# A change to a kernel

A Trainium2 kernel in raw Bass. Each change is traced through the code before it is run; then its result is given, and at the end why.

## The inputs

From the reference program:

~~~python
D_MODEL = 1024
BATCH = 1
SEQ = 256
DEPTH = 1
N_HEADS = 8
HEAD_DIM = 64
ATTN_WIDTH = N_HEADS * HEAD_DIM
ROPE_THETA = 10000.0
MOBA_BLOCK = 256
MOBA_TOPK = 3
Q_CHUNK = 64
SSM_GROUP_SIZE = 16
SSM_GROUPS = 32
SSM_WIDTH = SSM_GROUPS * SSM_GROUP_SIZE
SSM_STATE = 64
DT_MIN = 0.001
DT_MAX = 0.1
IN_WIDTH = SSM_WIDTH + 3 * ATTN_WIDTH + 2 * D_MODEL
N_EXPERTS = 32
TOP_K = 4
D_FF = D_MODEL
SWIGLU_ALPHA = 1.702
SWIGLU_LIMIT = 7.0
MOE_BLOCK = 128
NORM_EPS = 1e-6
NEG_INF = -1e30
DEPTH_2 = 2
NEG_INF_2 = -1e30
TINY = 1e-30
D_FF_2 = 2816
Q_BLOCK = 128
MLA_HEADS = 8
MLA_NOPE = 64
MLA_ROPE = 32
MLA_V = 64
MLA_Q_LORA = 256
MLA_KV_LORA = 128
GLA_HEADS = 4
GLA_DK = 64
GLA_DV = 128
GLA_GATE_RANK = 16
GLA_GATE_TAU = 16.0
GLA_CHUNK = 64
NSA_HEADS = 16
NSA_KV_GROUPS = 4
NSA_HEAD_DIM = 64
NSA_CMP_LEN = 32
NSA_CMP_STRIDE = 16
NSA_CMP_HIDDEN = 128
NSA_SEL_LEN = 64
NSA_TOP_N = 16
NSA_WINDOW = 512
NSA_Q_BLOCK = 64
NSA_FORCE_SCORE = 1e4
HY_IN = sum(HY_SPLITS)
def setup_inputs(seed=0):
    out = dict(first_inputs(seed))
    for name, value in second_inputs(seed + 1).items():
        if name != "x":
            out[name + "_2"] = value
    return out
def setup_inputs(seed=0):
    import zlib
    import numpy as np
    out = dict(_drawn_inputs(seed))
    spreads = {}
    factors = {'ffn_post_g': 3.179,
     'ssm_lam_re': 200.0,
     'b_gate': 8.0,
     'b_up': 8.0,
     'b_down': 8.0,
     'ffn_norm_2': 3.745,
     'mix_norm_2': 3.271,
     'mla_q_norm_2': 8.0,
     'mla_kv_norm_2': 8.0,
     'gla_b_a_2': 3.35,
     'gla_out_norm_2': 7.688,
     'nsa_pos_k_2': 21.42,
     'final_norm_2': 22.846,
     'nsa_pos_v_2': 23.142,
     'ssm_c_re': 4.657}
    for name, (base, spread) in spreads.items():
        noise = np.random.default_rng([zlib.crc32(name.encode()), seed]).standard_normal(out[name].shape)
        drawn = base * np.exp(spread * noise) if base else spread * noise
        out[name] = jnp.asarray(drawn.astype(out[name].dtype))
    for name, factor in factors.items():
        out[name] = (out[name] * factor).astype(out[name].dtype)
    return out
~~~

## The kernel

This version passes the check below. Parts that the changes do not touch are left out, as marked.

~~~python
from contextlib import ExitStack
import numpy as np
import concourse.bass as bass
from concourse import mybir
F32 = mybir.dt.float32
F32R = mybir.dt.float32r
BF16 = mybir.dt.bfloat16
I32 = mybir.dt.int32
ALU = mybir.AluOpType
ACT = mybir.ActivationFunctionType
AX_X = mybir.AxisListType.X
P = 128
S = 256
TT = S // P
D = 1024
KT = D // P
# ... lines 17 to 21 left out
DFF = 1024
# ... lines 23 to 26 left out
STEP_WIDTH = 2 * STEP_GATE + STEP_TILES * D
MOE_SLOTS = 64
MOE_STEPS = 2
MOE_COLS = 512
MOE_PIECE = 4096
# ... lines 32 to 49 left out
HEADS, HD = 8, 64
# ... lines 51 to 90 left out
SIGNALS = """small_loaded step_dve step_act step_pool
 cond_loaded x_loaded cond_sig cond_ready ada_ready ada_rows ada_landed1 ada_landed2 qkv_landed qkv_half gcol_ready gcol_done wide_ready wide_read
# ... lines 93 to 100 left out
 moe_bias moe_head
# ... lines 102 to 116 left out
    def wait(self, at=None):
# ... lines 118 to 125 left out
class Batch:
    def __init__(self, q, k, v, out, low=None, first=True, last=True, gate=None, cmp=None):
        self.q, self.k, self.v, self.out, self.low, self.first, self.last, self.gate, self.cmp = q, k, v, out, low, first, last, gate, cmp
# ... lines 129 to 181 left out
    before = list(order)
# ... lines 183 to 236 left out
    it = k["plan"][f"ada{j}"]
# ... lines 238 to 247 left out
    it = k["plan"][f"step{i}"]
# ... lines 249 to 257 left out
        it, at = k["plan"]["ada2"], 2 * ADA_GROUP
    else:
        it = k["plan"][f"tail{g}"]
        at = it.at
        dve.wait_ge(it.sem, it.landed)
    r, bank = k["ada_r"][:, g, :], k["ps"][(4, 0, 1)[g]]
    bias, gain = (k["ring"][it.slot][:, at + i * 512:at + (i + 1) * 512] for i in range(2))
    dve.wait_ge(s["ada_ready"], 3 + KT * g)
    vs.mark(dve.tensor_tensor(r, bank, bias, ALU.add))
    vs.wait()
    plus, times = (((64, 128), None), (None, (0, 64)), ((0, 64), (64, 128)))[g]
    if plus:
        lo, hi = plus
        vs.mark(dve.scalar_tensor_tensor(out=r[lo:hi, :], in0=r[lo:hi, :], scalar=1.0, in1=gain[lo:hi, :], op0=ALU.add, op1=ALU.mult))
    if times:
        lo, hi = times
        vs.mark(dve.tensor_tensor(r[lo:hi, :], r[lo:hi, :], gain[lo:hi, :], ALU.mult))
    vs.wait()
    dve.drain().then_inc(s["ada_rows"], 1)
def ada_columns_tensor(k, pe):
    s = k["sig"]
    pe.wait_ge(s["ada_rows"], 1)
    for c in range(4):
        mm = pe.matmul(k["ps"][6][:, 4 * c:4 * c + 4], k["ada_r"][:, 0, c * P:(c + 1) * P], con(k, "ident")[:, 0:P:32], start=True, stop=True)
    mm.then_inc(s["gcol_ready"], 1)
def ada_columns_vector(k, dve):
    s = k["sig"]
    dve.wait_ge(s["gcol_ready"], 1)
    dve.tensor_copy(k["gcol"][:, :], k["ps"][6][:, 0:16]).then_inc(s["gcol_done"], 1)
def modulation(k, kt):
    at = 4 * (kt % 4) + kt // 4
# ... lines 289 to 295 stand in the diff
    pe.wait_ge(s["ada_rows"], g + 2)
    if i == 1:
        pe.wait_ge(s["wide_read"], 1)
    sel = con(k, "ident")[:, 32 * c:32 * c + 1].to_broadcast([P, P])
    pe.matmul(k["ps"][wide_bank(i)][:, :], sel, k["ada_r"][:, g + 1, :], start=True, stop=True).then_inc(s["wide_ready"], 1)
def ada_wide_scalar(k, act, i):
    s = k["sig"]
    g, c = WIDE_ROWS[i]
    at = (2 + 2 * g) * D + c * 512
    act.wait_ge(s["wide_ready"], i + 1)
    act.activation(k["rows"][:, at:at + 512], k["ps"][wide_bank(i)][:, :], ACT.Copy).then_inc(s["wide_read"], 1)
def angles_vector(k, dve):
    s = k["sig"]
    vs = k["vs"]
    vs.mark(dve.tensor_copy(k["posf"][:, :], k["posi"][:, :]))
    vs.wait()
    ang, turns, tmp = k["rope"][:, 0, :], k["rope"][:, 1, :], k["rope"][:, 2, :]
    for name, col, freq, w in ANGLES:
        lo, hi = ANGLE_AT[name]
        vs.mark(dve.tensor_scalar(ang[:, lo:hi], con(k, freq), k["posf"][:, col:col + 1], None, ALU.mult))
    vs.wait()
    reduce_angle(dve, vs, ang, turns)
    fold_quarter(dve, vs, ang, tmp, turns)
    dve.drain().then_inc(s["angles_ready"], 1)
def reduce_angle(dve, vs, ang, turns):
    vs.mark(dve.tensor_scalar(turns, ang, 1.0 / TWO_PI, ROUND, ALU.mult, ALU.add))
# ... lines 322 to 341 left out
def norm_stats_scalar(k, act, i):
    s = k["sig"]
    for t in range(TT):
        act.wait_ge(s["x_ready"], 2 * i + t + 1)
        act.activation(k["xn"][:, t, :], k["x"][:, t, :], ACT.Square, accum_out=k["ss"][:, t:t + 1]).then_inc(s["sumsq"], 1)
# ... lines 347 to 350 left out
def stream_squares_scalar(k, act, i):
    s = k["sig"]
    for t in range(TT):
        act.wait_ge(s["x_ready"], stream_at(i) + 3 + t)
        act.activation(k["xn"][:, t, :], k["x"][:, t, :], ACT.Square, accum_out=k["ss"][:, t:t + 1]).then_inc(s["sumsq"], 1)
    act.wait_ge(s["meansq"], i + 1)
    act.activation(k["ss"][:, 2:4], k["ss"][:, 2:4], ACT.Sqrt).then_inc(s["root"], 1)
def token_scale_vector(k, dve, i, squared=False):
    s, vs = k["sig"], k["vs"]
    dve.wait_ge(s["sumsq"], 2 * i + 2)
    dve.tensor_scalar(k["ss"][:, 2:4], k["ss"][:, 0:2], 1.0 / D, EPS, ALU.mult, ALU.add).then_inc(s["meansq"], 1)
# ... lines 362 to 418 left out
def norm_rows_vector(k, dve, i):
# ... lines 420 to 422 left out
    dve.tensor_scalar(k["ss"][:, 2:4], k["ss"][:, 0:2], 1.0 / D, EPS, ALU.mult, ALU.add).then_inc(s["meansq"], 1)
# ... lines 424 to 426 left out
    for t in range(TT):
        dve.tensor_scalar(k["xn"][:, t, :], k["x"][:, t, :], k["ss"][:, 4 + t:5 + t], None, ALU.mult).then_inc(s["xn_ready"], 1)
# ... lines 429 to 446 left out
def norm_turn_tensor(k, pe, i):
    s = k["sig"]
    pe.wait_ge(s["xn_ready"], 2 * i + 2)
    for b in range(4):
        for kk in range(2):
            for t in range(TT):
                kt = 2 * b + kk
                mm = pe.transpose(k["ps"][b][:, (kk * 2 + t) * P:(kk * 2 + t + 1) * P], k["xn"][:, t, kt * P:(kt + 1) * P], con(k, "ident"))
# ... lines 455 to 462 left out
        it = k["plan"][names[j]]
# ... lines 464 to 513 left out
    it = k["plan"][e.names[j]]
# ... lines 515 to 556 left out
    it = k["plan"]["w_u"]
# ... lines 558 to 686 left out
def angles_of(k, q):
    if q == 1:
        scratch = k["rows"][:, 0:2 * D]
# ... lines 690 to 768 left out
def ssm_tensor(k, pe):
    s = k["sig"]
    it = k["plan"]["ssm_b"]
# ... lines 772 to 799 left out
        it = k["plan"][f"qkv{2 * j + half}"]
# ... lines 801 to 814 left out
    for j in range(SSM_TILES):
# ... lines 816 to 821 left out
        if 11 <= j < 13:
            ada_wide_tensor(k, pe, j - 11)
        ada_step_tensor(k, pe, j)
    outputs(SSM_TILES // SSM_Q - 1)
    it = k["plan"]["w_glu"]
# ... lines 827 to 855 left out
def rows_turn_tensor(k, pe, jobs):
    s = k["sig"]
    pe.wait_ge(s["rows_dve"], 2)
    pe.wait_ge(s["wide_read"], 2)
# ... lines 860 to 909 left out
def out_bank(k, u, single):
    return k["ps"][6] if single else k["ps"][6 + u.pair % 2]
def attend_tensor(k, pe, batches, out_free=None, between=None, after=None, fill=None, single=False):
    s = k["sig"]
    fill = fill or {}
    mask, ident = k["mask_b"][:, 0, :], k["mask_b"][:, 1, :]
    def masks(u, banks):
        ends = [[banks[side][:, lo + keys - P:lo + keys] for side in range(2)] for lo, keys in ((0, P), (P, S))]
        if u.q(0, 0).shape[0] == HD:
            for end in ends:
                for half in range(2):
                    for side in range(2):
                        rows = slice(HD * side, HD * (side + 1))
                        mm = pe.matmul(end[side][:, HD * half:HD * (half + 1)], k["mask_h"][rows, half, :], ident[rows, rows], start=False, stop=True, skip_group_check=True)
# ... lines 924 to 942 left out
    def weigh(u):
        pe.wait_ge(s["pT_copied"], u.n + 1)
        if single and u.pair - u.first_pair >= 1:
            pe.wait_ge(s["o_copied"], u.pair)
        elif u.first and u.pair - u.first_pair >= 2:
# ... lines 948 to 950 left out
        elif u.first and out_free is not None:
            pe.wait_ge(*out_free)
        o = out_bank(k, u, single)
        end = u.last and u.cmp is None
        for side in range(2):
            pe.matmul(o[HD * side:HD * (side + 1), 0:S], u.v(side, 0), k["probT"][:, u.n % 2, side, 0:S], start=u.first, stop=False)
# ... lines 957 to 966 left out
    for n, u in enumerate(batches):
        if n + 2 < len(batches):
            if ("score", n + 2) in fill:
                fill["score", n + 2]()
            score(batches[n + 2])
        if ("turn", n) in fill:
            fill["turn", n]()
# ... lines 974 to 976 left out
        if after is not None and n in after:
            after[n]()
    if "weigh" in fill:
        fill["weigh"]()
    weigh(batches[-1])
def attend_vector(k, dve, batches, ending=None, fill=None, between=None):
# ... lines 983 to 1011 left out
    for n, u in enumerate(batches):
        normalise(u)
        if fill is not None and n in fill:
            fill[n]()
# ... lines 1016 to 1025 left out
def attend_scalar(k, act, batches, ending=None, single=False):
# ... lines 1027 to 1040 left out
    def out(u):
        act.wait_ge(s["o_ready"], u.pair + 1)
        act.activation(u.out, out_bank(k, u, single)[:, 0:S], ACT.Copy).then_inc(s["o_copied"], 1)
# ... lines 1044 to 1071 left out
def nsa_batches(k):
    out = []
    for h in range(0, NSA_H, 2):
        g, at = h // (NSA_H // NSA_G), 3 * h
        for br, (kT, v) in enumerate(((k["ksT"], k["nkv"]), (k["kwT"], k["nwv"]))):
            quad = 32 * (h // 2 % 4)
            out.append(Batch(
# ... lines 1079 to 1081 left out
                out=k["cat_hi"][:, h // 2, :], low=k["cat_lo"][:, h // 2, :], first=br == 0, last=br == 1,
# ... lines 1083 to 1104 left out
        it = k["plan"][f"merge0_{p}"]
        act.wait_ge(it.sem, it.landed)
    else:
        it = k["plan"][merge_item(p)]
# ... lines 1109 to 1118 left out
def rows_split_high(k, act, name, rows):
    act.activation(k[name + "_hi"][:, :, :], rows, ACT.Copy).then_inc(k["sig"]["in_w_hi"], 1)
def rows_split_low(k, dve, name, rows):
    s = k["sig"]
    dve.wait_ge(s["in_w_hi"], MERGE_AT[name])
    low_part(dve, k[name + "_lo"][:, :, :], rows, k[name + "_hi"][:, :, :]).then_inc(s["in_w_lo"], 1)
# ... lines 1125 to 1135 left out
def merge_part_tensor(k, pe, p):
    s = k["sig"]
    i, r = divmod(p, 3)
    rows = "m" if r < 2 else ("ys", "ya")[i % 2]
    if r == 0 and i >= 2:
        pe.wait_ge(s["merged"], 2 * i - 2)
    if p == 9:
        pe.wait_ge(s["heads_T_act"], 4)
        pe.wait_ge(s["heads_T_dve"], 4)
    if p == 2:
        pe.wait_ge(s["o_copied"], 4)
    merge_split_ready(k, pe, "hT" if r < 2 else rows)
    merge_split_ready(k, pe, p)
    hi, lo = merge_high(k, p), merge_low(k, p)
    for kk in range(4):
        kt = 4 * (r % 2) + kk if r < 2 else kk
        w = [part[:, kk * 512:(kk + 1) * 512] for part in (hi, lo)]
        for t in range(TT):
            if p < 2 and t == 0:
                if p == 1:
                    pe.matmul(k["ps"][merge_bank(0, 0, 0)][:, :], k["m_hi"][:, kt, 0:P], w[1], start=False, stop=kk == 3)
                continue
            h = [k[f"{rows}_{part}"][:, kt, t * P:(t + 1) * P] for part in ("hi", "lo")]
            mm = split_product(pe, k["ps"][merge_bank(i, r // 2, t)][:, :], h, w, kt == 0, kk == 3 and r > 0)
    mm.then_inc(s["merge_ready"], 1)
def first_gate_tensor(k, pe, p, rows, low):
    s = k["sig"]
    pe.wait_ge(s["in_w_hi"], MERGE_AT[p])
    if rows == "m_lo":
        pe.wait_ge(s["in_w_lo"], MERGE_AT["hT"])
# ... lines 1166 to 1172 stand in the diff
def first_gate_fill(k, pe):
    def lows():
        for p in range(2):
            first_gate_tensor(k, pe, p, "m_lo", False)
    return {
        ("turn", 0): lambda: first_gate_tensor(k, pe, 0, "m_hi", False),
        ("score", 3): lambda: first_gate_tensor(k, pe, 1, "m_hi", False),
        ("turn", 3): lows,
        "weigh": lambda: first_gate_tensor(k, pe, 0, "m_hi", True)}
def merge_turn_tensor(k, pe, c):
    s = k["sig"]
    pe.wait_ge(s["merged"], 4 * c + 4)
    for b in range(2):
        for kk in range(2):
            for t in range(TT):
                lo = (4 * c + 2 * b + kk) * P
                mm = pe.transpose(k["ps"][b][:, (2 * kk + t) * P:(2 * kk + t + 1) * P], k["xn"][:, t, lo:lo + P], con(k, "ident"))
        mm.then_inc(s["heads_T"], 1)
def merge_turned_scalar(k, act, c):
    s = k["sig"]
    for b in range(2):
        act.wait_ge(s["heads_T"], 4 + 2 * c + b + 1)
        for kk in range(2):
            ins = act.activation(cat_part(k, 0, 4 * c + 2 * b + kk), k["ps"][b][:, kk * S:(kk + 1) * S], ACT.Copy)
        ins.then_inc(s["heads_T_act"], 1)
# ... lines 1198 to 1212 left out
def merge_gated_vector(k, dve, i):
# ... lines 1214 to 1216 left out
    for t in range(TT):
        dve.wait_ge(s["merge_sig"], 2 * i + t + 1)
        m, branch = k["msig"][:, t, :], k["ps"][merge_bank(i, 1, t)][:, :]
        row = k["xn"][:, t, c * 512:(c + 1) * 512]
# ... lines 1221 to 1326 left out
        it = k["plan"][name]
# ... lines 1328 to 1375 left out
def post_norm_vector(k, dve, src, done, base, row):
    s, vs = k["sig"], k["vs"]
    def gained(u):
        half, t = divmod(u, 2)
        dve.wait_ge(done, u + 1)
        g = k["rows"][:, row * D + half * 512:row * D + (half + 1) * 512]
        vs.mark(dve.tensor_tensor(k["xn"][:, t, half * 512:(half + 1) * 512], src(half, t), g, ALU.mult))
    for u in range(3):
        gained(u)
    dve.wait_ge(done, 4)
    vs.mark(dve.tensor_tensor(k["ss"][:, 0:2], k["ss4"][:, :, 0], k["ss4"][:, :, 1], ALU.add))
    vs.wait()
    dve.tensor_scalar(k["ss"][:, 2:4], k["ss"][:, 0:2], 1.0 / D, EPS, ALU.mult, ALU.add).then_inc(s["post_mean"], 1)
    gained(3)
    dve.wait_ge(s["post_root"], base + 1)
    vs.mark(dve.reciprocal(k["ss"][:, 4:6], k["ss"][:, 2:4]))
    vs.wait()
    for t in range(TT):
        dve.scalar_tensor_tensor(out=k["x"][:, t, :], in0=k["xn"][:, t, :], scalar=k["ss"][:, 4 + t:5 + t], in1=k["x"][:, t, :], op0=ALU.mult, op1=ALU.add).then_inc(s["x_ready"], 1)
def moe_norm_scalar(k, act):
    s = k["sig"]
    for u in range(4):
        t, half = divmod(u, 2)
        act.wait_ge(s["moe_done"], u + 1)
        act.activation(k["junk"][:, :], k["total"][:, t, half * 512:(half + 1) * 512], ACT.Square, accum_out=k["ss4"][:, t, half:half + 1]).then_inc(s["post_square"], 1)
        act.wait_ge(s["post_square"], 4 + u + 1)
    act.wait_ge(s["post_mean"], 2)
    act.activation(k["ss"][:, 2:4], k["ss"][:, 2:4], ACT.Sqrt).then_inc(s["post_root"], 1)
def moe_norm_vector(k, dve):
    s, vs = k["sig"], k["vs"]
    def cols(half):
        return slice(half * 512, (half + 1) * 512)
    def gained(t, half):
        dve.wait_ge(s["moe_done"], 2 * t + half + 1)
# ... lines 1410 to 1415 stand in the diff
    vs.mark(dve.tensor_tensor(k["ss"][:, 0:2], k["ss4"][:, :, 0], k["ss4"][:, :, 1], ALU.add))
    vs.wait()
    dve.tensor_scalar(k["ss"][:, 2:4], k["ss"][:, 0:2], 1.0 / D, EPS, ALU.mult, ALU.add).then_inc(s["post_mean"], 1)
    gained(0, 1)
    dve.wait_ge(s["post_root"], 2)
    vs.mark(dve.reciprocal(k["ss"][:, 4:6], k["ss"][:, 2:4]))
    vs.wait()
    added(0, 0)
    added(1, 0)
    gained(1, 1)
    vs.wait()
    added(0, 1)
    added(1, 1)
class Unit:
    def __init__(self, n, p, at, width):
        self.n, self.p, self.at, self.width, self.light = n, p, at, width, width == 32
        self.first = self.last = None
class Event:
    def __init__(self, v, unit, i):
        self.v, self.unit, self.i = v, unit, i
        self.gate_parts = ((0, 2), (1, 3)) if unit.light else ((2 * i,), (2 * i + 1,))
        self.down_parts = (4, 5) if unit.light else (4 + i,)
        self.turn_at = self.down_at = v + 1
        self.begins, self.ends = i == 0, unit.light or i == 1
MOE_SECOND = 2
# ... lines 1441 to 1461 left out
def moe_plan():
    units, events, plan = [], [], []
    for a in range(MOE_SWEEPS):
        new, done = len(units), len(events)
        for p, kind in enumerate(MOE_KINDS):
# ... lines 1467 to 1471 left out
            for u, i in order:
                e = Event(len(events), u, i)
                u.first, u.last = e.v if e.begins else u.first, e.v
# ... lines 1475 to 1486 left out
def moe_stream():
# ... lines 1488 to 1497 left out
    first = [piece for piece in out if piece[:2] == (0, 0)]
    return first + [piece for piece in out if piece not in first], last
# ... lines 1500 to 1548 left out
def router_stats_scalar(k, act):
    s = k["sig"]
    for t in range(TT):
        act.wait_ge(s["x_ready"], 2 + t + 1)
        act.activation(k["xn"][:, t, :], k["x"][:, t, :], ACT.Square, accum_out=k["ss"][:, t:t + 1]).then_inc(s["sumsq"], 1)
# ... lines 1554 to 1560 left out
def router_stats_vector(k, dve):
# ... lines 1562 to 1572 left out
    dve.tensor_scalar(k["ss"][:, 2:4], k["ss"][:, 0:2], 1.0 / D, EPS, ALU.mult, ALU.add).then_inc(s["meansq"], 1)
# ... lines 1574 to 1578 left out
def first_slots_vector(k, dve):
    u = MOE_PLAN[0].units[0]
    for t in range(TT):
        ins = dve.tensor_scalar(k["ones"][:, t, 0:MOE_SLOTS], con(k, "time", u.at, u.at + MOE_SLOTS), k["place"][:, t, FIRST_EXPERT:FIRST_EXPERT + 1],
                                k["ss"][:, 4 + t:5 + t], ALU.is_equal, ALU.mult)
    ins.then_inc(k["sig"]["moe_ones"], 1)
def router_tensor(k, pe):
    s = k["sig"]
    for t in range(TT):
        pe.wait_ge(s["x_ready"], 2 + t + 1)
        if t == 1:
            pe.wait_ge(s["gcol_done"], 4)
        for b in range(2):
            for kk in range(4):
                kt = 4 * b + kk
                mm = pe.transpose(k["ps"][2 * t + b][:, kk * P:(kk + 1) * P], k["x"][:, t, kt * P:(kt + 1) * P], con(k, "ident"))
            mm.then_inc(s["xT_ready"], 1)
    pe.wait_ge(s["gcol_done"], 3)
    for t in range(TT):
        pe.wait_ge(s["hT_act"], 2 + t + 1)
        pe.wait_ge(s["hT_dve"], 2 + t + 1)
        for kt in range(KT):
            c = kt % 4
            mm = pe.matmul(k["ps"][4 + t][32 * c:32 * c + 32, 0:P], k["wr"][:, kt * E:(kt + 1) * E], k["hT"][:, kt, t * P:(t + 1) * P], start=kt < 4, stop=kt >= 4)
        mm.then_inc(s["router_pe"], 1)
    for t in range(TT):
# ... lines 1605 to 1610 stand in the diff
        pe.matmul(bank[:, 2 * E:3 * E], k["one_row"][:, :], k["chosen"][:, t, :], start=t == 0, stop=t == TT - 1)
    for t in range(TT):
        for j in range(3):
            mm = pe.matmul(k["ps"][7][j * E:(j + 1) * E, 0:1], k["chosen"][:, t, :], k["one_row"][:, 0:1], start=t == 0, stop=t == TT - 1)
    mm.then_inc(s["router_pe"], 1)
    bank = k["ps"][5]
    pe.matmul(bank[:, 0:E], con(k, "before"), k["chosen"][:, 0, :], start=True, stop=True)
    pe.matmul(bank[:, E:2 * E], con(k, "before"), k["chosen"][:, 1, :], start=True, stop=False)
    pe.matmul(bank[:, E:2 * E], k["one_row"][:, :], k["chosen"][:, 0, :], start=False, stop=True).then_inc(s["router_pe"], 1)
    pe.wait_ge(s["router_dve"], ROUTER_DVE["keys_ready"])
    pe.matmul(k["ps"][7][0:1, E:2 * E], con(k, "expert")[0:E, :], k["perm"][0:E, :], start=True, stop=True)
# ... lines 1622 to 1627 stand in the diff
            mm = pe.transpose(k["ps"][3][0:E, (2 * kind + t) * P:(2 * kind + t + 1) * P], rows[:, t, :], con(k, "ident"))
    mm.then_inc(s["router_pe"], 1)
def sort_sums_tensor(k, pe):
    s = k["sig"]
    pe.wait_ge(s["router_dve"], ROUTER_DVE["weights_T_done"])
    for kind in range(2):
        for t in range(TT):
            mm = pe.matmul(k["ps"][2][:, (2 * kind + t) * E:(2 * kind + t + 1) * E], k["wT"][0:E, kind, t * P:(t + 1) * P], k["perm"][0:E, :], start=True, stop=True)
    mm.then_inc(s["router_pe"], 1)
def bias_tensor(k, pe):
    s = k["sig"]
    pe.wait_ge(s["bias_loaded"], 64)
    for t in range(TT):
        for half in range(2):
            mm = pe.matmul(k["ps"][6 - 2 * t + half][:, :], k["wT"][0:E, 1, t * P:(t + 1) * P], k["b_down"][0:E, half * 512:(half + 1) * 512], start=True, stop=True)
        mm.then_inc(s["y_init"], 1)
def router_vector(k, dve):
    s, vs = k["sig"], k["vs"]
    dve.wait_ge(s["router_pe"], ROUTER_PE["router_ready"])
    lg = k["logits"]
    dve.wait_ge(s["gcol_done"], 4)
    vs.wait()
    for t in range(TT):
        vs.mark(dve.scalar_tensor_tensor(out=lg[:, t, :], in0=k["ps"][6][:, t * E:(t + 1) * E], scalar=k["ss"][:, 4 + t:5 + t], in1=k["router_c"][:, :], op0=ALU.mult, op1=ALU.add))
    vs.wait()
# ... lines 1653 to 1683 left out
        vs.mark(dve.scalar_tensor_tensor(out=k["place"][:, t, :], in0=k["ps"][5][:, t * E:(t + 1) * E], scalar=1.0, in1=k["chosen"][:, t, :], op0=ALU.add, op1=ALU.mult))
# ... lines 1685 to 1687 left out
    vs.mark(dve.tensor_scalar(k["place"][:, :, :], k["place"][:, :, :], 1.0, None, ALU.subtract))
# ... lines 1689 to 1711 left out
def bias_split_vector(k, dve):
# ... lines 1713 to 1715 left out
    b, r, parts = k["b_gu"], k["b_rest"], k["b_parts"]
# ... lines 1717 to 1725 left out
    dve.tensor_copy(parts[hi, :], r[hi, :]).then_inc(s["moe_bias"], 1)
# ... lines 1727 to 1812 left out
def moe_tensor(k, pe, sweep, part="whole"):
    s = k["sig"]
    plan = MOE_PLAN[sweep]
    def gate_up(e, between):
# ... lines 1817 to 1836 left out
        if v == 0:
            pe.wait_ge(s["moe_bias"], 1)
# ... lines 1839 to 1848 left out
    def down(e):
# ... lines 1850 to 1857 left out
        for f in range(4):
# ... lines 1859 to 1864 left out
            for c, piece in enumerate(w):
                lo = j * P + (32 * (2 * c + h) if u.light else MOE_SLOTS * h)
                hid = k["moe_hT"][v % 4][:, lo:lo + u.width]
                for half in range(2):
                    at = f * D + half * 512
# ... lines 1870 to 2018 left out
def moe_scalar(k, act, sweep, part="whole", ends=False):
# ... lines 2020 to 2022 left out
    def gathered(g):
        q = max(g - 1, 0)
        lo, hi = gather_columns(g)
        if q >= 2:
            act.wait_ge(s["moe_gu"], units[2 * (q - 1)].first)
# ... lines 2028 to 2077 left out
def moe_ahead(k, sp, n):
    a, p, j = MOE_STREAM[n]
    sp.dma_start(k["pieces"][n][:, :], k["src"]["moe"][MOE_PIECES * FIRST_EXPERT + j, :, :]).then_inc(k["moe_landed"][n], 16)
# ... lines 2081 to 2120 left out
def ffn_tensor(k, pe, q, nxt=None):
# ... lines 2122 to 2167 left out
    def down(m):
# ... lines 2169 to 2174 left out
        def product(ff, t, half):
            acts = [ffn_acts(k, part, m)[:, ff, t * P:(t + 1) * P] for part in ("act_hi", "act_lo")]
            at = ff * D + half * 512
# ... lines 2178 to 2264 left out
    it = k["plan"][f"ffn{q}_{m}"]
# ... lines 2266 to 2324 left out
def final_vector(k, dve):
    s, vs = k["sig"], k["vs"]
    dve.wait_ge(s["late_loaded"], 48)
    def gained(u):
# ... lines 2329 to 2331 left out
        vs.mark(dve.tensor_tensor(k["xn"][:, t, cols], k["x"][:, t, cols], k["final_row"][:, cols], ALU.mult))
    def mean(t):
# ... lines 2334 to 2336 left out
        dve.tensor_scalar(k["ss"][:, 2 + t:3 + t], k["ss"][:, t:t + 1], 1.0 / D, EPS, ALU.mult, ALU.add).then_inc(s["meansq"], 1)
    def finish(t):
# ... lines 2339 to 2341 left out
        dve.tensor_scalar(k["xn"][:, t, :], k["xn"][:, t, :], k["ss"][:, 4 + t:5 + t], None, ALU.mult).then_inc(s["xn_ready"], 1)
# ... lines 2343 to 2415 left out
    it = k["plan"]["lora"]
# ... lines 2417 to 2460 left out
def mla_turn_jobs(k):
    jobs, reads = [], []
    for b in range(4):
        for rows, dst in ((k["mq"], k["mqT"][0:MLA_QK, 2 * b:2 * b + 2, :].rearrange("p a b -> p (a b)")), (k["mk"], k["mkT"][b][0:MLA_QK, :])):
            jobs.append([(rows[:, t, h * MLA_QK:(h + 1) * MLA_QK], MLA_QK, ((h - 2 * b) * 2 + t) * P) for h in (2 * b, 2 * b + 1) for t in range(TT)])
            reads.append((dst, MLA_QK, 2 * S, *([MLA_QK ** -0.5] if rows is k["mq"] else [])))
# ... lines 2467 to 2672 left out
def nsa_query_rows(k, eng, steps, t, done, tmp):
    cos, sin = angle(k, k["cos"], f"b{t}"), angle(k, k["sin"], f"b{t}")
    rope_rotate(eng, steps, k["xn"][:, t, :].rearrange("p (h x) -> p h x", h=NSA_H), k["nq"][:, t, :].rearrange("p (h x) -> p h x", h=NSA_H),
                NSA_H, HD // 2, cos, sin, tmp)
    eng.drain().then_inc(done, 1)
def nsa_key_rows(k, eng, steps, t, w, done, tmp):
    cos, sin = angle(k, k["cos"], f"b{t}"), angle(k, k["sin"], f"b{t}")
    kd = k["kd"][:, t, w, :, :, :]
    rows = (k["nkv"], k["nwv"])[w]
    rope_rotate(eng, steps, kd[:, :, 0, :], rows[:, t, 0:NSA_G * HD].rearrange("p (h x) -> p h x", h=NSA_G), NSA_G, HD // 2, cos, sin, tmp)
# ... lines 2683 to 2689 left out
def nsa_turn_jobs(k):
# ... lines 2691 to 2696 left out
    four(lambda c, t: k["xn"][:, t, c * P:(c + 1) * P], k["nqT"], 8, HD ** -0.5)
# ... lines 2698 to 2702 left out
    it = k["plan"]["nsa_c"]
# ... lines 2704 to 2850 left out
def program(nc, src, out):
    ctx = ExitStack()
    with ctx:
# ... lines 2854 to 2863 left out
        def place(stack, name, shape, dt=F32):
            t = stack.enter_context(nc.sbuf_tensor(name, shape, dt))
            k[name] = t
            return t
        a = ExitStack()
        front = [place(a, f"piece{i}", [P, MOE_PIECE]) for i in (3, 5, 6, 7, 4)]
        place(a, "b_parts", [P, 4 * DFF // 2], BF16)
# ... lines 2871 to 2881 left out
        behind = place(ctx, "behind_ring", [P, 5 * MOE_PIECE + DFF - 3 * SLOT])
        place(ctx, "x", [P, TT, D])
# ... lines 2884 to 2892 left out
        place(ctx, "xn", [P, TT, D])
# ... lines 2894 to 2937 left out
        place(one, "rows", [P, 6 * D])
        k["qk"] = k["rows"][:, 0:2 * D].rearrange("p (t d) -> p t d", t=TT)
# ... lines 2940 to 2957 left out
        place(a, "table", [P, 4, 2, SSM_Q, S])
        place(a, "ssm_r", [P, 2, 2, 2, S])
        a.close()
        tables = [k["table"][:, q, :, :, :].rearrange("p a b c -> p (a b c)") for q in range(4)]
        k["tmp_dve_mix"], k["tmp_pool"] = (tables[q].rearrange("p (a b) -> p a b", a=4) for q in range(2))
        k["ssm_sig"] = tables[2][:, 0:1024].rearrange("p (a b) -> p a b", a=2)
        a = ExitStack()
        merge_rooms.append(place(a, "merge_room2", [P, 2048], F32R)[:, :])
        place(a, "ya_lo", [P, 4, S], F32R)
        merge_rooms.append(place(a, "merge_room3", [P, 2048], F32R)[:, :])
        place(a, "ys_hi", [P, 4, S], F32R)
        a.close()
        k["merge_rooms"] = merge_rooms
        a = ExitStack()
        place(a, "qkT", [P, 8, S])
        place(a, "yaT", [P, 4, S])
        place(a, "prob", [P, 2, 2, 3 * P])
        place(a, "probT", [P, 2, 2, 3 * P])
        place(a, "msig", [P, 2, 512])
        place(a, "cat0", [P, 2, 4, S], F32R)
        place(a, "ya_hi", [P, 4, S], F32R)
        k["qT"], k["kT"] = k["qkT"][:, 0:4, :], k["qkT"][:, 4:8, :]
        a.close()
        mix.close()
        first = dict(k)
# ... lines 2983 to 2990 stand in the diff
        k["b_down"] = k["xeT"][:, 1, :, :].rearrange("p a b -> p (a b)")
        for name in ("logits", "wexp", "chosen", "place", "over", "level"):
            place(moe, name, [P, TT, E])
        place(moe, "wr", [P, KT * E])
        k["moe_hT"] = [work[:, 1280:1536], work[:, 1536:1792], k["moe_hT_2"][:, :], k["wr"][:, :]]
        place(moe, "cum", [P, TT * E])
        place(moe, "router_c", [P, E])
        place(moe, "top8", [P, TT, 8])
        for name in ("keys", "perm", "most"):
            place(moe, name, [P, E])
        place(moe, "perm_b", [P, E], BF16)
        place(moe, "counts", [P, 4])
        place(moe, "order", [P, E], I32)
        place(moe, "crowded", [P, 1], I32)
        k["moe_gate"], k["moe_sg"], k["moe_up"] = work[:, 0:256], work[:, 256:512], work[:, 512:768]
        k["junk_row"] = work[:, 0:1024]
        k["moe_h"] = work[:, 768:1280].rearrange("p (a b) -> p a b", a=2)
        k["y_sb"], k["shareT"] = work[:, 1792:2304], work[:, 2304:2560]
        k["lgT"] = work[:, 512:768]
        k["wT"] = k["y_sb"].rearrange("p (a b) -> p a b", a=2)
        k["pieces"] = over_mix + [front[0], front[4]] + front[1:4] + [over_rows]
        k["total"] = k["hT"][:, :, :].rearrange("p a b -> p (a b)").rearrange("p (t d) -> p t d", t=TT)
        moe.close()
        one.close()
        k["ring"] = first["ring"] = ring
        first.update({n: k[n] for n in ("b_down", "b_gu", "b_rest", "b_parts", "logits", "wexp", "wT", "chosen", "place", "over", "level", "cum", "top8", "keys", "wr", "router_c", "lgT",
# ... lines 3017 to 3057 left out
        second["rsig"], second["rsig2"] = k["xn"][:, :, 0:512], k["xn"][:, :, 512:1024]
# ... lines 3059 to 3077 left out
        f = first
# ... lines 3079 to 3084 left out
            gain["mix", q] = k["params"][:, lo + q * KT:lo + (q + 1) * KT]
        moba, mla, nsa = moba_batches(f), mla_batches(second), nsa_batches(third)
        qk_jobs = [[(k["xn"][:, t, (2 * b + c) * P:(2 * b + c + 1) * P], P, (2 * c + t) * P) for c in range(2) for t in range(TT)] for b in range(4)]
        qk_reads = [(f["qkT"][:, 2 * b:2 * b + 2, :].rearrange("p a b -> p (a b)"), P, 2 * S, *([HD ** -0.5] if b < 2 else [])) for b in range(4)]
        qkv_dst = [f["qk"][:, :, 0:512], f["qk"][:, :, 512:1024], f["v"]]
        mix_bank = lambda half, t: k["ps"][4 + 2 * half + t][:, :]
        @block.sync
        def _(sp):
            def stream(items):
                for it in items:
                    if it.free is not None:
                        sp.wait_ge(*it.free)
                    name, i = it.src
                    if isinstance(it, Part):
                        sp.dma_start(k["ring"][it.slot][:, it.at:it.at + it.width], src[name][i, :, it.lo:it.lo + it.width]).then_inc(it.sem, 16)
                        continue
                    sp.dma_start(k["ring"][it.slot][:, 0:it.width], src[name][i, :, 0:it.width]).then_inc(k["landed"][it.slot], 16)
            s = k["sig"]
            sp.dma_start(f["cond"][:, 2 * KT:3 * KT], src["c"]).then_inc(s["cond_loaded"], 16)
            sp.dma_start(k["posi"][:, :], src["pos"]).then_inc(s["small_loaded"], 16)
            sp.dma_start(k["consts"][:, :], src["consts"]).then_inc(s["small_loaded"], 16)
            sp.dma_start(k["params"][:, :], src["params"]).then_inc(s["small_loaded"], 16)
            sp.dma_start(k["x"][:, :, :], src["x"].rearrange("o (t p) d -> p (o t) d", p=P)).then_inc(s["x_loaded"], 16)
            stream(before)
            sp.wait_ge(s["merge_ready"], 12)
            for j in range(3):
# ... lines 3111 to 3120 stand in the diff
            sp.dma_start(f["b_down"][0:E, :], src["b_down"]).then_inc(s["bias_loaded"], 16)
            sweeps_sync(f, sp)
            stream(after)
            sp.wait_ge(s["out_ready"], 12)
            sp.dma_start(k["final_row"][:, :], src["final_norm"]).then_inc(s["late_loaded"], 16)
            for t in range(TT):
                sp.wait_ge(k["sig"]["xn_ready"], 2 * 8 + t + 1)
                sp.dma_start(out.rearrange("o (t p) d -> p (o t) d", p=P)[:, t, :], k["xn"][:, t, :]).then_inc(k["sig"]["stored"], 16)
            sp.wait_ge(k["sig"]["stored"], 16 * TT)
        @block.scalar
        def _(act):
            s = k["sig"]
            for each in (k, f, second, third):
                each["acs"] = Steps(act, s["step_act"]) if each is k else k["acs"]
            cond_scalar(f, act)
            act.wait_ge(s["small_loaded"], 48)
            ssm_prep_scalar(f, act, 0)
            act.wait_ge(s["x_loaded"], 16)
            act.drain().then_inc(s["x_ready"], 2)
            norm_stats_scalar(k, act, 0)
            ssm_prep_scalar(f, act, 1)
            ssm_turns_scalar(f, act, 0)
            angles_scalar(f, act)
            ssm_turns_scalar(f, act, 1)
            ssm_trig_scalar(f, act, 0)
            ssm_trig_scalar(f, act, 1)
            ssm_turns_scalar(f, act, 2)
            ssm_turns_scalar(f, act, 3)
            first_norm_scalar(f, act)
            ssm_trig_scalar(f, act, 2)
            act.wait_ge(s["proj_ready"], 1)
            act.activation(f["uT"][:, 0:2, :].rearrange("p a b -> p (a b)"), k["ps"][0][:, :], ACT.Copy).then_inc(s["proj_act"], 1)
            ssm_trig_scalar(f, act, 3)
            act.wait_ge(s["proj_ready"], 2)
            act.activation(f["uT"][:, 2:4, :].rearrange("p a b -> p (a b)"), k["ps"][1][:, :], ACT.Copy).then_inc(s["proj_dve"], 1)
            rows_read_scalar(f, act, qkv_dst, 0)
            gelu_scalar(f, act, 0)
            rows_read_scalar(f, act, qkv_dst, 1)
            gelu_scalar(f, act, 1)
            for i in range(2):
                ada_wide_scalar(f, act, i)
            rows_read_scalar(f, act, qkv_dst, 2)
            gelu_scalar(f, act, 2)
            gelu_scalar(f, act, 3)
            act.activation(f["m_hi"][:, :, :], k["hT"][:, :, :], ACT.Copy).then_inc(s["in_w_hi"], 1)
            glu_scalar(f, act)
# ... lines 3167 to 3180 stand in the diff
            ffn_weights_high(k, act, 0, 0, 0)
            ffn_scalar(k, act, 0, gain["ffn", 0], lambda: in_weights_high(second, act, HY_IN, 0, 0))
            for half in range(2):
                ffn_norm_scalar(second, act, 3, gain["mix", 0], half)
            in_weights_high(second, act, HY_IN, 0, 1)
            in_weights_high(second, act, HY_IN, 1, 0)
            stream_squares_scalar(k, act, 3)
            in_weights_high(second, act, HY_IN, 1, 1)
            hy_read(second, act, 0, 0)
            for t in range(TT):
                lora_squares_scalar(second, act, t)
            lora_root_scalar(second, act)
            hy_read(second, act, 0, 1)
            turned_copy(second, act, True, lora_rows(second, 0)[1], 4, HY_T + 2)
            turned_copy(second, act, True, lora_rows(second, 2)[1], 6, HY_T + 4)
            in_weights_high(second, act, HY_IN, 2, 0)
            gla_soft_scalar(second, act)
            in_weights_high(second, act, HY_IN, 2, 1)
            lora_read(second, act, 0, 0)
            gla_exp_scalar(second, act)
            hy_read(second, act, 0, 2)
            in_weights_high(second, act, HY_IN, 3, 0)
            lora_read(second, act, 0, 1)
            in_weights_high(second, act, HY_IN, 3, 1)
            turned_copy(second, act, True, gla_heads(second, 1)[1], 5, HY_T + 6)
# ... lines 3206 to 3247 left out
        def _(dve):
# ... lines 3249 to 3259 left out
            ssm_mix_vector(f, dve)
            ada_vector(f, dve, 0)
            ada_columns_vector(f, dve)
            first_norm_vector(f, dve)
            ssm_mix_ends_vector(f, dve)
            dve.drain().then_inc(s["ssm_prep_dve"], 1)
            ssm_angles(f, dve, 2)
            k["vs"].mark(dve.tensor_copy(k["mask_b"][:, 0, :], con(k, "causal")))
            k["vs"].mark(dve.tensor_copy(k["mask_b"][:, 1, :], con(k, "ident")))
            k["vs"].mark(dve.tensor_copy(k["mask_h"][:, :, :].rearrange("p a b -> p (a b)"), con(k, "causal_keys")))
            ssm_angles(f, dve, 3)
            ssm_first_vector(f, dve)
            ssm_vector(f, dve, range(0, 11))
            ada_vector(f, dve, 1)
            ssm_vector(f, dve, range(11, 16))
            ada_vector(f, dve, 2)
            ssm_skip(f, dve, 3)
            for t in range(TT):
                dve.wait_ge(*((s["proj_act"], 3) if t == 0 else (s["proj_dve"], 3)))
                rope_rotate(dve, k["vs"], k["xn"][:, t, :].rearrange("p (h x) -> p h x", h=16), f["qk"][:, t, :].rearrange("p (h x) -> p h x", h=16), 16, 32,
                            angle(k, k["cos"], f"a{t}"), angle(k, k["sin"], f"a{t}"), f["tmp_dve_mix"])
                dve.drain().then_inc(s["rows_dve"], 1)
            ssm_gate_vector(f, dve, 0)
            turn_read(f, dve, qk_reads, 0, 1)
            ssm_gate_vector(f, dve, 1)
# ... lines 3285 to 3290 stand in the diff
            sort_vector(f, dve)
            sweeps_vector(f, dve)
            moe_norm_vector(f, dve)
            ffn_weights_low(k, dve, 0, 0, 0)
            ffn_vector(k, dve, 0, gain["ffn", 0])
            in_weights_low(second, dve, HY_IN, 0, 0)
            for u in range(3):
                ffn_add_vector(k, dve, 0, u)
            ffn_norm_vector(second, dve, 3, gain["mix", 0], 0)
            ffn_add_vector(k, dve, 0, 3)
            ffn_norm_vector(second, dve, 3, gain["mix", 0], 1)
            in_weights_low(second, dve, HY_IN, 0, 1)
            in_weights_low(second, dve, HY_IN, 1, 0)
            token_scale_vector(k, dve, 3)
            in_weights_low(second, dve, HY_IN, 1, 1)
            hy_read(second, dve, 1, 0)
            lora_norm_vector(second, dve)
            turned_copy(second, dve, False, rank_rows(second)[1], 7, HY_T + 1)
            turned_copy(second, dve, False, lora_rows(second, 1)[1], 5, HY_T + 3)
            gla_gate_vector(second, dve)
            in_weights_low(second, dve, HY_IN, 2, 0)
            hy_read(second, dve, 1, 1)
            in_weights_low(second, dve, HY_IN, 2, 1)
            for t in range(TT):
                lora_read(second, dve, 1, t)
# ... lines 3316 to 3332 left out
            attend_vector(second, dve, mla, lambda: gla_turned_vector(second, dve), fill={0: lambda: gla_out_vector(second, dve)},
# ... lines 3334 to 3372 left out
            dve.wait_ge(s["proj_dve"], NSA_BASE // 2 + 5)
            nsa_key_rows(third, dve, k["vs"], 1, 1, s["rows_dve"], k["tmp_dve"])
            nsa_turn_read(third, dve, 9, 1)
            attend_vector(third, dve, nsa)
            out_weights_low(third, dve, NSA_OUT, 1)
            for u in range(2):
                out_add_vector(third, dve, 8, u)
            ffn_weights_low(k, dve, 3, 0, 0)
            out_add_vector(third, dve, 8, 2)
            ffn_weights_low(k, dve, 3, 0, 1)
            ffn_norm_vector(k, dve, 7, gain["ffn", 3], 0)
            out_add_vector(third, dve, 8, 3)
            ffn_vector(k, dve, 3, gain["ffn", 3])
            final_vector(k, dve)
        @block.tensor
        def _(pe):
            s = k["sig"]
            for name, ahead in (("down_done", 2),):
                pe.drain().then_inc(s[name], ahead)
            norm_turn_tensor(k, pe, 0)
            pe.wait_ge(s["cond_ready"], 1)
            for j in range(3):
                ada_tensor(f, pe, j)
            ada_columns_tensor(f, pe)
            pe.wait_ge(s["hT_act"], 2)
            pe.wait_ge(s["hT_dve"], 2)
# ... lines 3399 to 3408 stand in the diff
            gather_tensor(f, pe, 0)
            sort_tensor(f, pe)
            sweeps(f, pe, moe_tensor)
            stream_turn_tensor(k, pe, 2, 0)
            ffn_tensor(k, pe, 0, nxt=3)
            in_first_tensor(second, pe, HY_IN)
            for t in range(TT):
                hy_project_tensor(second, pe, 0, t, (1,))
            hy_project_tensor(second, pe, 1, 0, (0,))
            pe.wait_ge(s["proj_act"], HY_BASE // 2 + 1)
            pe.wait_ge(s["proj_dve"], HY_BASE // 2 + 1)
            turn_one(second, pe, rank_rows(second)[0], 7)
            hy_project_tensor(second, pe, 1, 0, (1,))
            pe.wait_ge(s["lora_n"], 4)
            for c in range(3):
                turn_one(second, pe, lora_rows(second, c)[0], 4 + c)
            gla_gate_tensor(second, pe)
            hy_project_tensor(second, pe, 1, 1)
            lora_tensor(second, pe, 0)
            hy_project_tensor(second, pe, 2, 0)
            lora_tensor(second, pe, 1)
            hy_project_tensor(second, pe, 2, 1)
            pe.wait_ge(s["proj_act"], HY_BASE // 2 + 2)
            pe.wait_ge(s["proj_dve"], HY_BASE // 2 + 2)
            pe.wait_ge(s["lora_act"], 4)
# ... lines 3434 to 3461 left out
            attend_tensor(second, pe, mla, (s["gla_out"], 2), last_heads, fill={("score", 2): last_turned},
                          after={2: lambda: gla_turn_tensor(second, pe), 3: first_products})
# ... lines 3464 to 3510 left out
            attend_tensor(third, pe, nsa, (s["cmp_kT_read"], 2), window_keys, after={
# ... lines 3512 to 3532 left out
def on_rows(a, rows=P):
# ... lines 3534 to 3536 left out
def expert_pieces(gate, up, down_):
# ... lines 3538 to 3540 left out
    rows = down_.reshape(n, MOE_STEPS, 4, P, D).transpose(0, 1, 3, 2, 4).reshape(n, MOE_STEPS, P, MOE_PIECE)
    return np.concatenate([gate_up, rows], axis=1).reshape(n * MOE_PIECES, P, MOE_PIECE)
def ffn_pieces(gate, up, down_):
# ... lines 3544 to 3546 left out
    return np.concatenate([gate_up, down_.reshape(n, STEP_TILES, P, D).transpose(0, 2, 1, 3).reshape(n, P, -1)], axis=2)
# ... lines 3548 to 3579 left out
def layout(a):
# ... lines 3581 to 3613 left out
    arr["final_norm"] = np.broadcast_to(a["final_norm_2"], (P, D))
    rows = lambda v: np.repeat(v.reshape(4, 512), 32, axis=0)
    none = np.ones(D, np.float32)
    gains = np.stack([none, w["mix_pre_g"], w["mix_post_g"], none, w["ffn_pre_g"], w["ffn_post_g"]]).reshape(3, ADA_GROUP)
    arr["ada"] = np.zeros((9, P, SLOT), np.float32)
    for g in range(3):
# ... lines 3620 to 3623 left out
        arr["ada"][3 * g + 2, :, 2 * ADA_GROUP:ADA_TAIL] = np.concatenate([rows(a["ada_b"][0][cols]), rows(gains[g])], axis=1)
# ... lines 3625 to 3632 left out
    arr["b_gu"] = np.stack([w["b_gate"].reshape(E, 4, 256), w["b_up"].reshape(E, 4, 256)], axis=2).reshape(E, -1)
# ... lines 3634 to 3640 left out
    for j, it in enumerate(items):
# ... lines 3642 to 3647 left out
    kcv = np.stack([part[1].reshape(D, NSA_G, HD), part[2].reshape(D, NSA_G, HD)], axis=2).reshape(D, 512)
# ... lines 3649 to 3654 left out
def kernel(**inputs):
# ... lines 3656 to 3660 left out
    out = nc.dram_tensor("out", (1, S, D), F32, kind="ExternalOutput").ap()
# ... lines 3662 to 3664 left out
~~~

## The check

Each version is built for the chip and then run in the instruction-level simulator with its race detector on. The run must end, and the outputs must be finite and agree with the reference within bounds. A version can fail by a data race, a semaphore race, a deadlock, NaN or inf, wrong values, a read of memory that it has not written, or a refusal by the build. The simulator fills memory that was never written with NaN and refuses most reads of bytes that still belong to an earlier tile. The race detector takes semaphore waits and drains, with what follows from them, as order. Queue order serves between TensorE's matmuls and transposes, except in the row-tile case below; on another engine it does not order a compute instruction's write after an earlier compute instruction's read, whatever the distance. It also counts as data races, when nothing orders them, two engines on one PSUM bank and 32-partition quadrant, reads included; two matmuls from different row tiles of one tiling mode into one bank and quadrant; and two Pool instructions in which different Q7 cores both read or both write the same 16 partitions, the cores being counted from each operand's start partition. A wait on an engine's compute instruction covers its earlier compute instructions. Most reads of SBUF or PSUM bytes last written under another tensor's name are refused, padding included.

## Change 1, to the kernel above

~~~diff
--- before.py
+++ after.py
@@ -289,7 +289,7 @@
     return k["gcol"][:, at + 2:at + 3], k["gcol"][:, at:at + 1]
 WIDE_ROWS = ((0, 0), (0, 1), (1, 2), (1, 3))
 def wide_bank(i):
-    return (0, 0, 6, 7)[i]
+    return (0, 0, 0, 1)[i]
 def ada_wide_tensor(k, pe, i):
     s = k["sig"]
     g, c = WIDE_ROWS[i]
@@ -1166,7 +1166,7 @@
     if low:
         pe.wait_ge(s["in_w_lo"], MERGE_AT[p])
     if p == 0 and rows == "m_hi" and not low:
-        pe.wait_ge(s["wide_read"], 4)
+        pe.wait_ge(s["wide_read"], 2)
     w = merge_low(k, p) if low else merge_high(k, p)
     for kk in range(4):
         pe.matmul(k["ps"][merge_bank(0, 0, 0)][:, :], k[rows][:, 4 * p + kk, 0:P], w[:, kk * 512:(kk + 1) * 512], start=p == 0 and rows == "m_hi" and not low and kk == 0, stop=False)
@@ -1410,6 +1410,7 @@
         vs.mark(dve.tensor_tensor(k["xn"][:, t, cols(half)], k["total"][:, t, cols(half)], k["rows"][:, 5 * D + half * 512:5 * D + (half + 1) * 512], ALU.mult))
     def added(t, half):
         dve.scalar_tensor_tensor(out=k["x"][:, t, cols(half)], in0=k["xn"][:, t, cols(half)], scalar=k["ss"][:, 4 + t:5 + t], in1=k["x"][:, t, cols(half)], op0=ALU.mult, op1=ALU.add).then_inc(s["x_ready"], 1)
+    dve.wait_ge(s["wide_read"], 4)
     gained(0, 0)
     gained(1, 0)
     dve.wait_ge(s["post_square"], 8)
@@ -1605,6 +1606,8 @@
         pe.wait_ge(s["router_dve"], ROUTER_DVE[f"folded_read {t}"])
         mm = pe.matmul(k["ps"][6][:, t * E:(t + 1) * E], k["lgT"][:, t * P:(t + 1) * P], con(k, "fold"), start=True, stop=True)
     mm.then_inc(s["router_pe"], 1)
+    for i in (2, 3):
+        ada_wide_tensor(k, pe, i)
     pe.wait_ge(s["router_dve"], ROUTER_DVE["chosen"])
     bank = k["ps"][6]
     for t in range(TT):
@@ -1622,6 +1625,7 @@
     pe.matmul(k["ps"][7][0:1, 2 * E:3 * E], k["counts"][0:E, 0:1], k["perm"][0:E, :], start=True, stop=True).then_inc(s["router_pe"], 1)
 def sort_tensor(k, pe):
     s = k["sig"]
+    pe.wait_ge(s["wide_read"], 4)
     pe.wait_ge(s["router_dve"], ROUTER_DVE["weights_ready"])
     for kind, rows in enumerate((k["place"], k["wtok"])):
         for t in range(TT):
@@ -2983,8 +2987,8 @@
         moe = ExitStack()
         over_mix = [place(moe, "piece0", [P, MOE_PIECE])]
         a = ExitStack()
-        place(a, "b_gu", [P, 2 * DFF])
-        place(a, "b_rest", [P, 2 * DFF])
+        k["b_gu"] = first["rows"][:, 3 * D:5 * D]
+        k["b_rest"] = k["xn"][:, :, :].rearrange("p a b -> p (a b)")
         a.close()
         over_mix += [place(moe, f"piece{i}", [P, MOE_PIECE]) for i in (1, 2)]
         place(moe, "xeT", [P, 2, KT, 2 * MOE_SLOTS])
@@ -3111,10 +3115,9 @@
                 sp.dma_start(f["b_gu"][j * E:(j + 1) * E, :], src["b_gu"]).then_inc(s["bias_loaded"], 16)
             moe_ahead(f, sp, 3)
             moe_ahead(f, sp, 0)
+            moe_ahead(f, sp, 1)
             sp.wait_ge(s["out_ready"], 2)
             moe_ahead(f, sp, 5)
-            sp.wait_ge(s["moe_bias"], 1)
-            moe_ahead(f, sp, 1)
             sp.wait_ge(s["out_ready"], 4)
             moe_ahead(f, sp, 2)
             moe_ahead(f, sp, 4)
@@ -3167,14 +3170,14 @@
             turn_read(f, act, qk_reads, 0, 0)
             act.wait_ge(s["rows_dve"], 2)
             merge_split_high(f, act, 1)
-            for i in (2, 3):
-                ada_wide_scalar(f, act, i)
             attend_scalar(f, act, moba, single=True)
             merge_scalar(f, act)
             sqrt_table_scalar(f, act)
             router_weights_scalar(f, act)
             post_norm_scalar(f, act, s["out_ready"], (1, 2, 3, 4), mix_bank, s["post_square"], 0)
             router_stats_scalar(f, act)
+            for i in (2, 3):
+                ada_wide_scalar(f, act, i)
             router_scalar(f, act)
             sweeps_scalar(f, act)
             moe_norm_scalar(f, act)
@@ -3285,6 +3288,7 @@
             attend_vector(f, dve, moba, fill={1: lambda: stream_split_low(f, dve), 2: lambda: merge_split_low(f, dve, 0)})
             merge_vector(f, dve)
             bias_split_vector(f, dve)
+            dve.wait_ge(s["moe_bias"], 1)
             post_norm_vector(f, dve, mix_bank, s["post_square"], 0, 2)
             router_stats_vector(f, dve)
             router_vector(f, dve)
@@ -3399,10 +3403,8 @@
             u_tensor(f, pe, 0)
             ssm_tensor(f, pe)
             rows_turn_tensor(f, pe, qk_jobs)
-            for i in (2, 3):
-                ada_wide_tensor(f, pe, i)
             turned(k, pe, 4)
-            attend_tensor(f, pe, moba, (s["wide_read"], 4), fill=first_gate_fill(f, pe), single=True)
+            attend_tensor(f, pe, moba, (s["wide_read"], 2), fill=first_gate_fill(f, pe), single=True)
             merge_tensor(f, pe)
             router_const_tensor(f, pe)
             router_tensor(f, pe)
~~~

### Trace

1. The hunks in order:
   - `wide_bank` changes (0,0,6,7) to (0,0,0,1), so wide 2 and 3 use PSUM banks 0 and 1.
   - `first_gate_tensor` waits `wide_read` 2, not 4.
   - `moe_norm_vector` gains a wait on `wide_read` 4.
   - `router_tensor` gains `ada_wide_tensor` for i = 2, 3. It reads `ada_r[:, 2, :]`.
   - `sort_tensor` gains a wait on `wide_read` 4.
   - `b_gu` becomes `rows[:, 3D:5D]` and `b_rest` becomes all of `xn`.
   - SP issues `moe_ahead` 1 earlier and drops its `moe_bias` wait.
   - ACT runs wide 2, 3 after `router_stats_scalar`.
   - DVE waits `moe_bias` 1 before `post_norm_vector`.
   - PE drops wide 2, 3 before attention, and `attend_tensor` takes `wide_read` 2.

2. Counts of `wide_ready` and `wide_read`. The first pair, i = 0, 1, is unchanged: `if i == 1: pe.wait_ge(s["wide_read"], 1)` guards bank 0, and `rows_turn_tensor` waits `wide_read` 2. ACT waits `i + 1`, so 3 and 4 for the late pair, and PE increments to 3 and 4 in that order. During attention the total is 2, and both changed waits ask for 2. No wait asks for 4 before the late pair is issued: the only two are in `sort_tensor`, after `router_tensor`, and in `moe_norm_vector`, after the sweeps. The counts close.

3. Destinations. `at = (2 + 2 * g) * D + c * 512`. For i = 2 this is 4096 + 1024 = 5120 = 5D; for i = 3 it is 5632. ACT writes `rows[:, 5D:6D]`. `b_gu` covers 3072 to 5120, so they touch without overlapping. Wide 0 and 1 fill 2D:3D, the row that `post_norm_vector(..., 0, 2)` reads. The row at 5D is read only by `gained` of `moe_norm_vector`, where `dve.wait_ge(s["wide_read"], 4)` covers both ACT writes.

4. Does PE overwrite bank 0 or 1 while someone still reads them? `router_tensor` puts x transposes in bank `2 * t + b`, so t = 0 uses banks 0 and 1. Before the router products PE waits `hT_act` and `hT_dve` at 3 and then 4, the completions of the readers. Wide 2 and 3 are issued after that. Bank 0's earlier wide readers are covered by `wide_read` 2. Both outputs are 512 fp32, one bank each, with `start=True`. Closed for entry.

5. Is there a deadlock? ACT now blocks on `wide_ready` 3 before `router_scalar`. PE reaches wide 2 after `hT_act` 4, `hT_dve` 4 and the `folded_read` counts of `router_dve`. The last are DVE's. If `hT_act` 3 and 4 came from `router_scalar`, ACT and PE would wait on each other. The tail of `router_stats_scalar` (lines 1554 to 1560) is left out. It has seven lines where `stream_squares_scalar` needs two for the root, so there is room for the reads, though the increments are not visible. Nothing printed shows the cycle.

6. Who leaves bank 0 and 1 next? The rest of `router_tensor` writes banks 6, 7, 5 and 3, and `sort_sums_tensor` writes 2. `bias_tensor` takes `6 - 2 * t + half`: 6, 7, 4, 5. `sort_tensor` waits `wide_read` 4 ahead of its own work and the sweeps. One call lies between: `gather_tensor(f, pe, 0)`, before that wait. Its banks and waits are left out. If it writes bank 0 or 1 with only `moe_ones` as its gate, ACT's read of wide 2 or 3 would be unordered with it. If it uses another bank, or waits on an ACT count from after the wide reads, the matter closes. The printed lines do not decide this, and it stays the largest open point.

7. Is `ada_r` still intact at router time? `pe.wait_ge(s["ada_rows"], g + 2)` asks 3, met long before. Its placement is left out. The expert pieces loaded after `merge_ready` 12 lie over the mix region and the front rooms; no printed line puts `ada_r` under them. `con(k, "ident")` is read in the same function by the transposes, so it is live.

8. `b_gu` in `rows`. SP waits `merge_ready` 12 before the three loads of 32 partitions by 2048 columns; `rows[:, 3D:5D]` is 2048 wide, matching `reshape(E, -1)` = 2048. Printed users of `rows` are 0:2D (`qk`), 2D:3D and 5D:6D, all disjoint. Piece 8 is `over_rows`, left out; a piece is 4096 columns and, if it lies inside `rows`, must spare 5D. It would then cover row 2, read by DVE after the bias split, so a load ordered after row 2's reads also follows the bias reads. Writes and reads both carry the name `rows`.

9. `b_rest` in `xn`. The shape is TT * D = 2048 columns, equal to `2 * DFF`. The earlier reader is `merge_turn_tensor`, whose last transposes raise `heads_T` to 8. DVE takes part in the turned reads (`heads_T_dve`), within `merge_vector`, whose text is left out; `bias_split_vector` follows it in the same queue. The later writer is `gained` in `post_norm_vector`, writing `xn` on DVE over bytes the split reads. The Trainium skill, on VectorE, states that its drain gap is not a data fence, so a wait is needed: `dve.wait_ge(s["moe_bias"], 1)` is tied to the split's last copy, `.then_inc(s["moe_bias"], 1)`, and covers the earlier ones. ACT's square into `xn` in `router_stats_scalar` waits `x_ready` 3, which DVE raises after that. `moe_norm_scalar` writes `junk`; `post_norm_scalar` is left out, and a square into `xn` there would collide with the split.

10. `moe_ahead` 1. Piece 1 is placed where `b_gu` and `b_rest` were, 8 + 8 KiB = 16 KiB = 4096 fp32, so its address does not move. The first half was already written by DMA at `merge_ready` 12. The second half was first written by DVE after `merge_vector`; now a DMA writes it at `merge_ready` 12. What is still live there then? The candidates are `msig`, written by ACT after the last gate product, and `cat0`, read by the output products. In the last mix group: `qkT` 8 KiB, `yaT` 4, `prob` 6, `probT` 6, then `msig` at +24 and `cat0` at +28. With the group at about +16 KiB in the mix region, `msig` starts at about +40 and piece 1 (16 to 32) holds only rooms done at `merge_ready` 12. Piece 2 (32 to 48) would then meet `msig` and `cat0`, which agrees with its wait on `out_ready` 4. The real start is in left-out lines; the existing waits fit this layout.

11. Does dropping SP's `moe_bias` wait expose another load? Pieces 5, 2 and 4 keep their `out_ready` waits. None of them held `b_gu` or `b_rest`, which sat in piece 1's place. `b_parts` sits in the front group after piece 4 and is not touched.

12. Legality: the new ACT and PE forms are the old instructions with other banks. `k["xn"][:, :, :].rearrange("p a b -> p (a b)")` is contiguous, and an AP can be sliced as `b_gu[j * E:(j + 1) * E, :]`. The stack now holds less before piece 1, so space does not grow.

13. Weighing. No printed line shows a fault. The riskiest new accesses are the late wide reads of banks 0 and 1, closed by `pe.wait_ge(s["wide_read"], 4)` in `sort_tensor` except for `gather_tensor`, and `b_rest` in `xn`, closed by the `moe_bias` wait. Each displaced buffer has received a matching wait. A pass is forecast; if it fails, a data race over bank 0 or 1, or over piece 1's second half, is the likeliest form.

Verdict before the run: it passes the check (chance of passing: 64 in 100).

### Result

The version failed with a semaphore race.

~~~text
SemaphoreRace: SP (I-142) increments semaphore 171:bias_loaded from 48 to 64 and is not ordered after DVE (I-13011)'s wait for it >= 48, which can be met by SP (I-131) (incremented it to 16), SP (I-132) (incremented it to 32), SP (I-133) (incremented it to 48) and also by SP (I-132) (incremented it to 32), SP (I-133) (incremented it to 48) and this update: on hardware the wait may pass after either.
~~~

## Trying a fix

The message sets SP's fourth load on `bias_loaded`, `b_down` (I-142, 48 to 64), against DVE's wait for 48. The three `b_gu` loads (I-131 to I-133) should supply that count. DMA completions are not ordered by their queue, so `b_down`'s 16 could stand in for I-131's. The deleted `sp.wait_ge(s["moe_bias"], 1)` had put I-142 after DVE's wait, because the split raises `moe_bias` later in DVE's own stream. The remaining `out_ready` waits do not follow that DVE wait. Step 11 checked only the buffers behind the removed wait. A repair can order `b_down` after DVE's wait. The old place, after piece 5, also restores order for pieces 2 and 4 and `sweeps_sync`, while piece 1 stays early. Among the printed waits, `bias_tensor` counts all 64, and the late `wide_read` increments follow those that its waits counted.

~~~diff
--- before.py
+++ after.py
@@ -3119,4 +3119,5 @@
             sp.wait_ge(s["out_ready"], 2)
             moe_ahead(f, sp, 5)
+            sp.wait_ge(s["moe_bias"], 1)
             sp.wait_ge(s["out_ready"], 4)
             moe_ahead(f, sp, 2)
~~~

The `b_down` load now follows `moe_bias`, hence DVE's wait for 48, and no count changes. No new cycle appears: the split needs the three bias loads, which SP issues before this wait, and the base kernel waited at the same place. The open risks are the ones the race may have hidden: piece 1's second half loaded at `merge_ready` 12, `b_rest` in `xn`, and `gather_tensor`'s unseen banks beside the late wide reads. They keep the chance well below certainty. Chance of passing: 73 in 100.

The patched version passed the check.

The run bears out that the increment of `b_down` lacked an order against DVE's wait, and ordering it after the increments that the wait counts would also have served; it is a simulator run, and the patched version was not run on a chip. The patch cures the race with more order than needed: pieces 2 and 4 now wait for `moe_bias` too, as they did in the base kernel. Directly before the `b_down` load would do. That I-13011 stands before the split's last copy rests on left-out lines; the passing run agrees with it.

## Why change 1 failed

The rule that decides the case: an increment that a wait did not count is safe when it is ordered after the wait, or after the increments that the wait counted. The base kernel supplied the first kind of order through the `moe_bias` wait on SP. The Trainium skill's DMA page supports the rule: with two DMAs in flight on one semaphore, a later one's engine completions can fill the count early. A chip could therefore split stale bias bytes.

The trace in hindsight. Step 11 went wrong. It asked "Does dropping SP's `moe_bias` wait expose another load?" and answered only for pieces 5, 2 and 4 and the memory they cover. It did not follow the queue to the next load that is not a piece, and did not count its semaphore.

The printed code gives three increments in the `j` loop, a fourth from `b_down`, and `pe.wait_ge(s["bias_loaded"], 64)` for all of them. A reader that needs `b_gu` alone can be expected to wait for 48. Step 2 counted `wide_read` with care; `bias_loaded` got no such count.

Step 13's "Each displaced buffer has received a matching wait" weighed buffers and left out semaphores, so its forecast of a pass was wrong and the likeliest failures that it named were data races only. Step 12 says the stack holds less before piece 1, but `a.close()` had already freed both tensors, as step 10 rightly assumed. Step 6 lists bank 3 among the writes of the rest of `router_tensor`; the printed transposes into bank 3 that come after the wide products are in `sort_tensor`, behind its wait on `wide_read` 4, so nothing else in that step changes. The possible race on bank 0 or 1 through `gather_tensor` did not appear: the patched version has the same lines there, and the race detector accepts them.

To carry over. When a wait is deleted from a queue, list every later increment that it ordered and check each semaphore that has a consumer waiting for a partial count. The deleted wait may have been what kept a later increment behind that consumer's wait, or behind the increments which that wait counts; for DMA loads that share the semaphore, as here, one of the two orders has to remain as long as the wait asks for a partial count.
